# Two transformer blocks: gated recurrence, window, memory and latent attention, feed-forward

A Trainium2 kernel in Tile, and a series of changes to it. Each change is traced through the code, then its result is given.

The kernel keeps the residual as eight [128, 512] tiles `x` and passes it through a mixing phase, a memory attention, feed-forward networks and a second block. Many products use F32R high and low parts: `split` writes the two parts and `mm3` sums three matmuls in one PSUM bank. In the first mixing phase `gla_core`, `window` and `fillers` are generators, and a loop of 40 rounds advances them in turn, so that independent work for the engines is issued interleaved. Tiles of one tag share that tag's slots, often a single one, and a new tile gets its slot at its first write, after every access of the holder is done. `set_banks(pg=3, pc=4, po=1)` divides the eight PSUM banks among three tags in the same way.

## The inputs

The reference program's inputs, by name, type and shape:

~~~text
x: float32 [1, 512, 1024]
mem: float32 [1, 256, 1024]
positions: int32 [1, 512]
norm_mix: float32 [1, 1024]
w_in: float32 [1, 1024, 5376]
lower_bounds: float32 [2, 2, 512]
hg_norm: float32 [1, 512]
attn_sink: float32 [1, 8]
w_br_rec: float32 [1, 512, 1024]
w_br_att: float32 [1, 512, 1024]
w_mix_out: float32 [1, 1024, 1024]
norm_mem: float32 [1, 1024]
norm_mem_kv: float32 [1, 1024]
w_mem_q: float32 [1, 1024, 1024]
w_mem_kv: float32 [1, 1024, 2048]
w_mem_o: float32 [1, 1024, 1024]
norm_ffn: float32 [1, 1024]
w_up: float32 [1, 1024, 5632]
conv_w: float32 [1, 3, 2816]
conv_b: float32 [1, 2816]
w_down: float32 [1, 2816, 1024]
final_norm: float32 [1024]
ffn1_norm_2: float32 [2, 1024]
ffn1_w_gate_2: float32 [2, 1024, 2816]
ffn1_w_up_2: float32 [2, 1024, 2816]
ffn1_w_down_2: float32 [2, 2816, 1024]
mix_norm_2: float32 [2, 1024]
ffn2_norm_2: float32 [2, 1024]
ffn2_w_gate_2: float32 [2, 1024, 2816]
ffn2_w_up_2: float32 [2, 1024, 2816]
ffn2_w_down_2: float32 [2, 2816, 1024]
a_w_in_2: float32 [1, 1024, 1184]
a_q_a_norm_2: float32 [1, 384]
a_w_q_up_2: float32 [1, 384, 768]
a_kv_a_norm_2: float32 [1, 256]
a_w_kv_up_2: float32 [1, 256, 1024]
a_q_head_norm_2: float32 [1, 96]
a_k_head_norm_2: float32 [1, 96]
a_w_pool_2: float32 [1, 4, 128, 128]
a_pool_scale_2: float32 [1, 512]
a_w_out_2: float32 [1, 1024, 1024]
c_w_in_2: float32 [1, 1024, 3072]
c_conv_w_2: float32 [1, 3, 1024]
c_w_out_2: float32 [1, 1024, 1024]
~~~

## The kernel

This version passes the check below. Parts that the changes do not touch are left out, as marked.

~~~python
from contextlib import ExitStack
import numpy as np
import concourse.bass as bass
import concourse.tile as tile
from concourse import mybir
from concourse._compat import with_exitstack
F32 = mybir.dt.float32
F32R = mybir.dt.float32r
U8 = mybir.dt.uint8
I32 = mybir.dt.int32
AF = mybir.ActivationFunctionType
ALU = mybir.AluOpType
AX = mybir.AxisListType
S = 512
D = 1024
M = 256
NF = 22
HF = NF // 2
EPS = 1e-6
BIG = 3.0e38
TINY = 2.0 ** -60
LEVELS = (32, 16, 8, 4, 2, 1)
PCOLS = {}
# ... lines 24 to 33 left out
NPAR = _n
CCOLS = {}
# ... lines 36 to 39 left out
NCST = _n
NMSK = 32 * 5
def ts(i, n=128):
    return slice(i * n, (i + 1) * n)
@with_exitstack
def two_blocks(ctx: ExitStack, tc: tile.TileContext, a: dict, out: bass.AP, upto=99):
    nc = tc.nc
    one = ctx.enter_context(tc.tile_pool(name="one", bufs=1))
    wp = ctx.enter_context(tc.tile_pool(name="wp", bufs=3))
    tp = ctx.enter_context(tc.tile_pool(name="tp", bufs=3))
    phase = [one]
    def slot(tag, shape=(128, 512), dt=F32, pool=None):
        return (pool or one).tile(list(shape), dt, tag=tag, name=tag)
    def mslot(i):
        return phase[0].tile([128, 520], F32, tag=f"s{i}", name=f"s{i}")
    def tmp(n=512, dt=F32):
        return tp.tile([128, 520], dt, tag="tmp", name="tmp")[:, :n]
    def ctmp(n=512):
        return phase[0].tile([128, 512], F32, tag="ctmp", name="ctmp", bufs=3)[:, :n]
    pcount = [0]
    banks = [None, 0]
    def set_banks(**bufs):
        if banks[0] is not None:
            banks[0].__exit__(None, None, None)
        banks[0] = tc.tile_pool(name="pp", bufs=1, space=bass.MemoryType.PSUM, reuse_waits="tile")
        banks[1] = banks[0].__enter__()
        banks.append(bufs)
    ctx.callback(lambda: banks[0].__exit__(None, None, None))
    def bank(tag):
        bufs = banks[-1]
        tag = tag if tag in bufs else "pc" if "pc" in bufs else "pg"
        return banks[1].tile([128, 512], F32, tag=tag, name=tag, bufs=bufs[tag])
    def psum():
        return bank("pg")
    def cpsum():
        return bank("pc")
    def npsum():
        return bank("pn")
    def opsum():
        return bank("po")
    par = one.tile([128, NPAR], F32, name="par")
    cst = one.tile([128, NCST], F32, name="cst")
    msk = one.tile([128, NMSK], U8, name="msk")
    nc.sync.dma_start(par, a["par"])
    x = [one.tile([128, 512], F32, name=f"x{c}") for c in range(8)]
    def P(name, i, n=1):
        o = PCOLS[name] + i
        return par[:, o:o + n]
    def C(name, n, i=0):
        o = CCOLS[name] + i
        return cst[:, o:o + n]
# ... lines 91 to 93 left out
    def weights(src, n, view=None):
# ... lines 95 to 99 left out
        wr = pool.tile([128, 1024], F32, tag="wr" + sfx, name="wr", bufs=bufs + (sfx == ""))
        wh = pool.tile([128, 1024], F32R, tag="wh" + sfx, name="wh", bufs=bufs)
        wl = pool.tile([128, 1024], F32R, tag="wl" + sfx, name="wl", bufs=bufs)
# ... lines 103 to 105 left out
        return wh, wl
    def mm3(ps, lh, ll, rh, rl, first, last):
        nc.tensor.matmul(ps, lh, rh, start=first, stop=False)
        nc.tensor.matmul(ps, lh, rl, start=False, stop=False)
        nc.tensor.matmul(ps, ll, rh, start=False, stop=last)
    def split(src, ht, lt):
        nc.scalar.copy(ht, src)
        nc.vector.tensor_tensor(lt, src, ht.bitcast(F32), ALU.subtract)
    def split_g(src, g, ht, lt):
        nc.scalar.activation(ht, src, AF.Copy, scale=g)
        nc.vector.scalar_tensor_tensor(lt, src, g, ht.bitcast(F32), ALU.mult, ALU.subtract)
    def unit(w, n, kc, cols=128):
        return weights(w[n], kc * cols, lambda t: t.rearrange("p (k m) -> p k m", k=kc))
    def project(w, n, kc, ah, al, ps=None, cols=128, w0=None):
        wh, wl = unit(w, n, kc, cols) if w0 is None else w0
        ps = psum() if ps is None else ps
        for k in range(kc):
            mm3(ps, wh[:, ts(k, cols)], wl[:, ts(k, cols)], ah[k], al[k], k == 0, k == kc - 1)
        return ps
    def project2(w, n, kc, ah, al):
        wh, wl = weights(w[n:n + 2].rearrange("n p k m -> p n k m"), 2 * kc * 128,
                         lambda t: t.rearrange("p (n k m) -> p n k m", n=2, k=kc))
        res = []
        for j in range(2):
            ps = psum()
            for k in range(kc):
                o = ts(j * kc + k)
                mm3(ps, wh[:, o], wl[:, o], ah[k], al[k], k == 0, k == kc - 1)
            res.append(ps)
        return res
    class Acc:
        def __init__(self, tag):
            self.t = (phase[0] if tag == "acc2" else one).tile([128, 512], F32, tag=tag, name=tag, bufs=1)
            self.n = 0
        def add(self, src, scale=1.0, last=False, n=512, eng=None):
            if self.n == 0:
                nc.scalar.activation(self.t[:, :n], src, AF.Square, scale=scale)
            else:
                q = tmp(n)
                nc.scalar.activation(q, src, AF.Square, scale=scale)
                (nc.vector if last else eng or nc.gpsimd).tensor_tensor(self.t[:, :n], self.t[:, :n], q, ALU.add)
            self.n += 1
    def keep(n=4):
        keep.i = (keep.i + 1) % 8
        return one.tile([128, 8], F32, tag=f"kp{keep.i}", name="kp")[:, :n]
    keep.i = 0
    def small(n=8):
        return tp.tile([128, 16], F32, tag="sm", name="sm", bufs=12)[:, :n]
    mhalf = one.tile([128, 8], F32, name="mhalf")
    nc.vector.memset(mhalf, -0.5)
    def colsum(src, nt=4, rows=128, ps=None, o=0):
        r = rows if isinstance(rows, slice) else slice(0, rows)
        ps = npsum() if ps is None else ps
        for i in range(nt):
            nc.tensor.matmul(ps[:, o + i:o + i + 1], src[r, ts(i)], ones[r, 0:1], start=True, stop=True)
        return ps
    def rsqrt(ms, n):
        r = keep(n)
        nc.gpsimd.tensor_tensor(r, ms, mhalf[:, :n], ALU.pow)
        return r
    def rstd(src, width, nt=4, rows=128):
        ps = colsum(src, nt, rows)
        ms = small(nt)
        nc.vector.tensor_scalar(ms, ps[:, :nt], 1.0 / width, EPS, ALU.mult, ALU.add)
        return rsqrt(ms, nt)
    def spread_ps(col, nt=4):
        ps = npsum()
        for i in range(nt):
            nc.tensor.matmul(ps[:, ts(i)], col[:, i:i + 1].to_broadcast([128, 128]), ident, start=True, stop=True)
        return ps
    def spread(col, nt=4, tag="rb"):
        ps = spread_ps(col, nt)
        pool, bufs = (one, 2) if tag == "rb" else (phase[0], 1)
        rb = pool.tile([128, 512], F32, tag=tag, name=tag, bufs=bufs)[:, :nt * 128]
        nc.scalar.copy(rb, ps[:, :nt * 128])
        return rb
    xh = [None] * 8
    xl = [None] * 8
    def xtiles(c):
        xh[c] = slot(f"xh{c}", dt=F32R)
        xl[c] = slot(f"xl{c}", dt=F32R)
    class Prep:
        def __init__(self, gain, i0=0):
            self.gain, self.i0 = gain, i0
            self.acc = Acc("acc")
        def operand(self, c):
            xtiles(c)
            split_g(x[c], P(self.gain, self.i0 + c), xh[c], xl[c])
        def __call__(self, c):
            self.operand(c)
            self.acc.add(x[c], last=c == 7)
        def finish_col(self):
            self.col = rstd(self.acc.t, D)
        def finish_row(self):
            self.rb = spread(self.col)
    def hslot(i):
        return slot(f"hh{i}", dt=F32R), slot(f"hl{i}", dt=F32R)
    def residual(ps, c, rb=None, f=1.0):
        if rb is None:
            nc.vector.tensor_tensor(x[c], x[c], ps, ALU.add)
        else:
            t = tmp()
            nc.vector.scalar_tensor_tensor(t, ps, f, rb, ALU.mult, ALU.mult)
            nc.vector.tensor_tensor(x[c], x[c], t, ALU.add)
# ... lines 210 to 251 left out
    def dump():
        for c in range(8):
            nc.sync.dma_start(out[ts(c)], x[c])
    def steps(gen, n):
        for _ in range(n):
            if next(gen, gen) is gen:
                return
    mixers = tc.tile_pool(name="mix", bufs=1)
    phase[0] = mixers.__enter__()
    set_banks(pg=3, pc=4, po=1)
    QR, FZF, FZB, GR, QA, KA, VA, GTR, GTA = 0, 4, 8, 12, 16, 20, 21, 22, 30
# ... lines 263 to 282 left out
    prep.finish_row()
    rb, rcol = prep.rb, prep.col
    cos, sin = slot("hl6"), slot("hl7")
    ang, kq, ta = ctmp(), ctmp(), ctmp()
    nc.vector.tensor_copy(ang, posi)
    nc.vector.tensor_scalar(ang, ang, C("invf", 1), None, ALU.mult)
# ... lines 289 to 293 left out
    pi32 = float(np.float32(3.1415925))
    nc.vector.tensor_scalar(ang, ang, pi32, -pi32, ALU.min, ALU.max)
    nc.scalar.activation(ta, ang, AF.Abs)
    nc.vector.tensor_scalar(ta, ta, -1.0, float(np.pi / 2), ALU.mult, ALU.add)
# ... lines 298 to 300 left out
    lbt = one.tile([128, 32], F32, name="lbt")
    lb, fa, fb = lbt[:, 0:8], lbt[:, 8:16], lbt[:, 16:24]
    for d in range(2):
        l0, l1 = P("lower_bounds", 8 * d, 4), P("lower_bounds", 8 * d + 4, 4)
        mx, e0, e1 = small(4), small(4), small(4)
        nc.vector.tensor_tensor(mx, l0, l1, ALU.max)
        nc.vector.tensor_tensor(e0, l0, mx, ALU.subtract)
        nc.vector.tensor_tensor(e1, l1, mx, ALU.subtract)
        nc.scalar.activation(e0, e0, AF.Exp)
        nc.scalar.activation(e1, e1, AF.Exp)
# ... lines 311 to 315 left out
    tinyc = one.tile([128, 1], F32, name="tinyc")
    nc.vector.memset(tinyc, TINY)
    nsink = one.tile([128, 8], F32, name="nsink")
    nc.vector.tensor_scalar(nsink, P("attn_sink", 0, 8), -1.0, None, ALU.mult)
    scan = phase[0].tile([128, 520], F32, name="scan")
    nc.gpsimd.memset(scan, 1.0)
    nc.gpsimd.memset(scan.rearrange("p (c i) -> p c i", i=65)[:, :, 0:1], 0.0)
    SWAP = [(i + 8) % 16 if i < 16 else i for i in range(32)]
    def rotated(ps, dst):
        t, u = tmp(), tmp()
        nc.vector.tensor_tensor(t, ps, rb, ALU.mult)
        nc.vector.stream_shuffle(u, t, SWAP)
        nc.gpsimd.tensor_tensor(t, t, cos, ALU.mult)
        nc.vector.tensor_tensor(u, u, sin, ALU.mult)
        nc.vector.tensor_tensor(dst, t, u, ALU.add)
    va = slot("hl5")
    ka = slot("hl4", dt=F32R)
    rt = mslot(9)[:, :512]
    rotated(ps_ka, rt)
    qa = [(rt, ka, "hl6")]
    vt = tmp()
    nc.vector.tensor_tensor(vt, ps_va, rb, ALU.mult)
    ps = opsum()
    for i in range(4):
        nc.tensor.transpose(ps[:, ts(i)], vt[:, ts(i)], ident)
    nc.scalar.copy(va, ps)
    for c in range(4):
        rt = mslot(2 * c + 1)[:, :512]
        rotated(project(win, QA + c, 8, xh, xl), rt)
        qa.append((rt, slot(f"hl{c}", dt=F32R), f"hh{8 + c}"))
    mskf = ctmp(NMSK)
    nc.sync.dma_start(mskf, a["msk"])
    nc.vector.tensor_copy(msk, mskf)
    def gla_proj(h):
        b = h % 2
        q = mslot(b)[:, :512]
        t, u = tmp(), tmp()
        nc.vector.tensor_tensor(t, project(win, QR + h, 8, xh, xl), rb, ALU.mult)
        nc.scalar.activation(u, t, AF.Tanh, scale=0.5)
        nc.vector.scalar_tensor_tensor(q, u, 1.0, t, ALU.add, ALU.mult)
        nc.vector.tensor_scalar(q, q, float(0.5 * 128 ** -0.5), None, ALU.mult)
        res = [q]
        yield
        for d, z in ((0, FZF), (1, FZB)):
            t = tmp()
            nc.vector.tensor_tensor(t, project(win, z + h, 8, xh, xl), rb, ALU.mult)
            nc.scalar.activation(t, t, AF.Tanh, scale=0.5)
            i = 4 * d + h
            nc.vector.tensor_scalar(t, t, fa[:, i:i + 1], fb[:, i:i + 1], ALU.mult, ALU.add)
            k = mslot(2 + 2 * d + b)[:, :512]
            nc.vector.tensor_scalar(k, t, -1.0, 1.0, ALU.mult, ALU.add)
            cc = mslot(6 + 2 * d + b)
            cv = cc.rearrange("p (c i) -> p c i", i=65)
            nc.gpsimd.memset(cv[:, :, 0:1], 0.0)
            nc.scalar.activation(cv[:, :, 1:65], t.rearrange("p (c i) -> p c i", i=64), AF.Ln, bias=tinyc)
            nc.vector.tensor_tensor_scan(cc, scan, cc, 0.0, ALU.mult, ALU.add)
            res += [k, cv]
            if d == 1:
                heads[h] = res
            yield
    heads = {}
    def gx(dt=F32):
        return phase[0].tile([128, 512], dt, tag="gx", name="gx", bufs=4)
    def gla_core(h):
        q, kf, cf, kb, cb = heads[h]
        incf, incb = cf[:, :, 1:65], cb[:, :, 0:64]
        s4 = phase[0].tile([128, 2560], F32, tag="big", name="big")
        sd = s4.rearrange("p (a b) -> p a b", b=640)[:, :, 0:128]
        sb = phase[0].tile([128, 128], F32, tag="sb", name="sb", bufs=2)
        sb3 = sb.rearrange("p (a b) -> p a b", b=32)
        def blocks(lt, rt):
            ps = cpsum()
            for i in range(4):
                for j in range(4):
                    o = ts(4 * i + j, 32)
                    nc.tensor.matmul(ps[ts(j, 32), ts(i, 32)], lt[:, o], rt[:, o], start=True, stop=True)
            return ps[:, 0:128]
        ks = ctmp()
        nc.gpsimd.tensor_tensor(ks, kf, kb, ALU.add)
        nc.scalar.copy(sb, blocks(q, ks))
        yield
        for li, m in enumerate(LEVELS):
            nb = 32 // m
            sh = [128, 8, nb, m]
            ka_, qa_ = gx(), gx()
            half = lambda t, s: t.rearrange("p (c b t j) -> p c b t j", c=8, t=2, j=m)[:, :, :, s, :]
            flat = lambda t, s: t.rearrange("p (b t j) -> p b t j", t=2, j=m)[:, :, s, :]
            inner = lambda t, s: t.rearrange("p c (b t j) -> p c b t j", t=2, j=m)[:, :, :, s, :]
            bdf, bdb = [c[:, :, 0:64].rearrange("p c (b j) -> p c b j", j=2 * m)[:, :, :, m:m + 1].to_broadcast(sh)
                        for c in (cf, cb)]
            nc.gpsimd.tensor_tensor(half(ka_, 0), bdf, inner(incf, 0), ALU.subtract)
            nc.gpsimd.tensor_tensor(half(qa_, 1), inner(incf, 1), bdf, ALU.subtract)
            nc.gpsimd.tensor_tensor(half(ka_, 1), inner(incb, 1), bdb, ALU.subtract)
            nc.gpsimd.tensor_tensor(half(qa_, 0), bdb, inner(incb, 0), ALU.subtract)
            nc.scalar.activation(ka_, ka_, AF.Exp)
            nc.scalar.activation(qa_, qa_, AF.Exp)
# ... lines 412 to 414 left out
            if m == 32:
                ps = cpsum()
                for i in range(4):
                    for g in range(4):
                        r, cl = ts(4 * i + g, 32), ts(4 * i + (g ^ 1), 32)
                        nc.tensor.matmul(ps[ts(g, 32), ts(i, 32)], ka_[:, r], qa_[:, cl], start=True, stop=True)
                for g in range(4):
                    nc.scalar.copy(sd[ts(g, 32), :, ts(g ^ 1, 32)],
                                   ps[ts(g, 32), 0:128].rearrange("p (a b) -> p a b", b=32))
            else:
                mk = msk[:, ts(li - 1, 32)].unsqueeze(1).to_broadcast([128, 4, 32])
                nc.vector.copy_predicated(sb3, mk, blocks(ka_, qa_).rearrange("p (a b) -> p a b", b=32))
# ... lines 427 to 430 left out
        for d, k, cv, inc in ((0, kf, cf, incf), (1, kb, cb, incb)):
            ex = phase[0].tile([128, 16], F32, tag="ex", name="ex", bufs=2)
            nc.gpsimd.memset(ex, 0.0)
            t1 = cv[:, :, 64]
            nc.vector.tensor_copy(ex[:, 0:8:4], t1[:, 1:8:4])
# ... lines 436 to 442 left out
            nc.scalar.activation(ex, ex, AF.Exp)
            ea, eb = gx(), gx()
            nc.scalar.activation(v3(ea), inc, AF.Exp)
            nc.gpsimd.tensor_tensor(v3(eb), cv[:, :, 64:65].to_broadcast([128, 8, 64]), inc, ALU.subtract)
            nc.scalar.activation(eb, eb, AF.Exp)
            qc, kc = (ea, eb) if d == 0 else (eb, ea)
            nc.vector.tensor_tensor(qc, qc, q, ALU.mult)
            nc.vector.tensor_tensor(kc, kc, k, ALU.mult)
            side.append((kc, qc))
            exs.append(ex)
            yield
        ps = cpsum()
        for i in range(4):
            for d in range(2):
                kc, qc = side[d]
                r, cl = (0, 64) if d == 0 else (64, 0)
                nc.tensor.matmul(ps[r:r + 64, ts(i, 64)], kc[:, i * 128 + r:i * 128 + r + 64],
                                 qc[:, i * 128 + cl:i * 128 + cl + 64], start=True, stop=True)
        for r, cl in ((0, 64), (64, 0)):
            nc.scalar.copy(sd[r:r + 64, :, cl:cl + 64], ps[r:r + 64, 0:256].rearrange("p (a b) -> p a b", b=64))
        yield
        for w, eo in ((128, 0), (256, 8)):
            nb = 512 // (2 * w)
            nbank = 1 if w == 128 else 2
            v4 = lambda t: t.rearrange("p (b t c i) -> p b t c i", b=nb, t=2, i=64)
            pss = [None, None]
            if w == 128:
                pss = [cpsum()] * 2
            for d in range(2):
                kc, qc = side[d]
                first, second = (kc, qc) if d == 0 else (qc, kc)
                xx = ctmp()
                ev = exs[d][:, eo:eo + 8].rearrange("p (b t c) -> p b t c", b=nb, t=2).unsqueeze(4)
                for s, srcs in ((0, first), (1, second)):
                    for bb in range(nb):
                        nc.vector.tensor_tensor(
                            v4(xx)[:, bb, s], v4(srcs)[:, bb, s],
                            ev[:, bb, s].to_broadcast([128, w // 64, 64]), ALU.mult)
                if w == 128:
                    for bb in range(2):
                        ko, qo = (2 * bb, 2 * bb + 1) if d == 0 else (2 * bb + 1, 2 * bb)
                        nc.tensor.matmul(pss[0][:, ts(2 * bb + d)], xx[:, ts(ko)], xx[:, ts(qo)],
                                         start=True, stop=True)
                else:
                    ps = cpsum()
                    ko, qo = (0, 1) if d == 0 else (1, 0)
                    for r in range(2):
                        nc.tensor.matmul(ps[:, ts(r, 256)], xx[:, ts(2 * ko + r)], xx[:, ts(qo, 256)],
                                         start=True, stop=True)
                    o = 2 * ko * 512 + qo * 256
                    nc.scalar.copy(bass.AP(s4.tensor, s4.offset + o, [s4.ap[0], [512, 2], [1, 256]]),
                                   ps.rearrange("p (a b) -> p a b", b=256))
            if w == 128:
                nc.scalar.copy(bass.AP(s4.tensor, s4.offset + 128, [s4.ap[0], [1280, 2], [384, 2], [1, 128]]),
                               pss[0].rearrange("p (a d b) -> p a d b", a=2, d=2))
            yield
        for j in range(4):
            nc.scalar.copy(sd[ts(j, 32), :, ts(j, 32)], sb[ts(j, 32)].rearrange("p (a b) -> p a b", b=32))
        po = cpsum()
        for i in range(4):
            nc.tensor.matmul(po, vr[i][:, ts(h)], s4[:, ts(i, 512)], start=i == 0, stop=i == 3)
        sq = ctmp()
        nc.scalar.activation(sq, po, AF.Square)
        nc.vector.scalar_tensor_tensor(gs[h], po, P("hg_norm", h), gs[h], ALU.mult, ALU.mult)
        rc = rstd(sq, 128)
        yield
        pr = spread_ps(rc)
        nc.vector.scalar_tensor_tensor(gs[h], gs[h], 0.5, pr, ALU.mult, ALU.mult)
        yield
    def softmax_tail(p, offs, den, extra=None):
        rd = small(4)
        if extra is not None:
            nc.vector.tensor_tensor(den, den, extra, ALU.add)
        nc.vector.reciprocal(rd, den)
        for i in range(4):
            o0, o1 = offs[i], offs[i + 1]
            nc.vector.tensor_scalar(p[:, o0:o1], p[:, o0:o1], rd[:, i:i + 1], None, ALU.mult)
    def ptile():
        return phase[0].tile([128, 1280], F32, tag="p", name="p", bufs=2)
    def hcols(n=4):
        return [phase[0].tile([128, 4], F32, tag="hc", name="hc", bufs=8) for _ in range(n)]
    woffs = (0, 256, 640, 1024, 1280)
    def window():
        for c in range(4):
            pts = []
            for half in range(2):
                hd = c + 4 * half
                rows = ts(half, 64)
                p = ptile()
                nm, mx, den, es = hcols(4)
                for i in range(4):
                    lo, hi = max(0, i - 1), min(4, i + 2)
                    n = (hi - lo) * 128
                    sc = cpsum()
                    o = slice(lo * 128, hi * 128)
                    mm3(sc[:, :n], *[t[rows, ts(i)] for t in qa[c]], ka[rows, o], kal[rows, o], True, True)
                    if i in (1, 2):
                        sv = sc[:, :512].rearrange("p (a b) -> p a b", b=256)[:, :, 0:128]
                        mv = C("wm", 256).rearrange("p (a b) -> p a b", b=128)
                    else:
                        sv = sc[:, 128:256] if i == 0 else sc[:, 0:128]
                        mv = C("wm", 128, 128) if i == 0 else C("wm", 128)
                    nc.vector.tensor_tensor(sv, sv, mv, ALU.min)
                    nc.vector.tensor_reduce(mx[:, i:i + 1], sc[:, :n], AX.X, ALU.max)
                    nc.vector.tensor_scalar(nm[:, i:i + 1], mx[:, i:i + 1], -0.125, nsink[:, hd:hd + 1],
                                            ALU.mult, ALU.min)
                    nc.scalar.activation(p[:, woffs[i]:woffs[i] + n], sc[:, :n], AF.Exp, bias=nm[:, i:i + 1],
                                         scale=0.125, accum_out=den[:, i:i + 1])
                    yield
                nc.scalar.activation(es, nm, AF.Exp, bias=P("attn_sink", hd))
                softmax_tail(p, woffs, den, es)
                pts.append(p)
            po = opsum()
            def values(i, pbs):
                lo, hi = max(0, i - 1), min(4, i + 2)
                for j in range(hi - lo):
                    for half in range(2):
                        o = (lo + j) * 128 + 64 * half
                        nc.tensor.matmul(po[ts(half, 64), ts(i)], va[:, o:o + 64], pbs[half][:, ts(j)],
                                         start=j == 0, stop=j == hi - lo - 1)
            prev = None
            for i in range(4):
                n = min(4, i + 2) - max(0, i - 1)
                pbs = []
                for half, p in enumerate(pts):
                    pt = cpsum()
                    for j in range(n):
                        nc.tensor.transpose(pt[:, ts(j)], p[:, woffs[i] + j * 128:woffs[i] + j * 128 + 128], ident)
                    pb = slot(f"hh{4 + i % 2 * 2 + half}")
                    nc.scalar.copy(pb[:, :n * 128], pt[:, :n * 128])
                    pbs.append(pb)
                if prev is not None:
                    values(*prev)
                prev = i, pbs
                yield
            values(*prev)
            t = slot(f"hh{8 + c}")
            nc.scalar.copy(t, po)
            oa.append(t)
            yield
    oa, sgr, sga, gs = [], [], [], []
    def gate(c, base, dst, tag):
        t = slot(tag)
        nc.vector.tensor_tensor(t, project(win, base + c, 8, xh, xl), rb, ALU.mult)
        nc.scalar.activation(t, t, AF.Tanh, scale=0.5)
        dst.append(t)
    def swish2(c):
        t, u = slot(f"hl{8 + c}"), tmp()
        nc.vector.tensor_tensor(t, project(win, GR + c, 8, xh, xl), rb, ALU.mult)
        nc.scalar.activation(u, t, AF.Tanh, scale=0.5)
        nc.vector.scalar_tensor_tensor(t, u, 1.0, t, ALU.add, ALU.mult)
        gs.append(t)
    wgen = window()
    vps = [psum(), psum(), psum(), opsum()]
    for k2 in range(4):
        wh, wl = weights(a["w_in_v"][0][:, 2 * k2:2 * k2 + 2], 1024, lambda t: t.rearrange("p (k m) -> p k m", m=512))
        for kk in range(2):
            k = 2 * k2 + kk
            for i in range(4):
                nc.tensor.matmul(vps[i], xh[k][:, ts(i)], wh[:, ts(kk, 512)], start=k == 0, stop=False)
                nc.tensor.matmul(vps[i], xl[k][:, ts(i)], wh[:, ts(kk, 512)], start=False, stop=False)
                nc.tensor.matmul(vps[i], xh[k][:, ts(i)], wl[:, ts(kk, 512)], start=False, stop=k == 7)
    vr = []
    for i in range(4):
        v = mslot(10 + i)[:, :512]
        nc.scalar.activation(v, vps[i], AF.Copy, scale=rcol[:, i:i + 1])
        vr.append(v)
    for i, (rt, h, tag) in enumerate(qa):
        qa[i] = h, slot(tag, dt=F32R)
        split(rt, *qa[i])
    ka, kal = qa.pop(0)
    pg = gla_proj(0)
    for _ in range(3):
        steps(pg, 1)
        steps(wgen, 4)
    def fillers():
        for h in range(4):
            swish2(h)
            yield
            if h < 3:
                g = gla_proj(h + 1)
                for _ in range(3):
                    steps(g, 1)
                    yield
            if h < 2:
                for c in range(4):
                    gate(4 * h + c, GTR, sgr, f"hh{4 * h + c}")
                    yield
        for c in range(8):
            gate(c, GTA, sga, f"hl{c}")
            yield
    def cores():
        for h in range(4):
            yield from gla_core(h)
    fill, core = fillers(), cores()
    next(fill)
    for n in range(40):
        steps(core, 2)
        if n < 19:
            steps(wgen, 5)
        if n == 19:
            steps(wgen, 99)
        steps(fill, 1)
    yh, yl = [], []
    for c, t in enumerate(oa):
        h, l = slot(f"xh{c}", dt=F32R), slot(f"xl{c}", dt=F32R)
        split(t, h, l)
        yh.append(h)
        yl.append(l)
    for c in range(0, 8, 2):
        for j, ps in enumerate(project2(a["w_br_att"], c, 4, yh[:4], yl[:4])):
            nc.vector.scalar_tensor_tensor(sga[c + j], sga[c + j], 1.0, ps, ALU.add, ALU.mult)
    for c, t in enumerate(gs):
        h, l = slot(f"xh{4 + c}", dt=F32R), slot(f"xl{4 + c}", dt=F32R)
        split(t, h, l)
        yh.append(h)
        yl.append(l)
    kmh, kml = [], []
    macc = Acc("acc2")
    for c2 in range(4):
        t = mslot(c2)[:, :512]
        nc.sync.dma_start(t.rearrange("p (k m) -> p k m", k=2),
                          a["mem"][c2 * 256:(c2 + 1) * 256].rearrange("(k p) m -> p k m", p=128))
        h, l = hslot(8 + c2)
        for j in range(2):
            c = 2 * c2 + j
            o = ts(j, 256)
            split_g(t[:, o], P("norm_mem_kv", c), h[:, o], l[:, o])
            macc.add(t[:, o], n=256, last=c == 7)
            kmh.append(h[:, o])
            kml.append(l[:, o])
    mh, ml = [], []
    for c in range(0, 8, 2):
        for j, ps in enumerate(project2(a["w_br_rec"], c, 4, yh[4:], yl[4:])):
            t = sgr[c + j]
            nc.vector.scalar_tensor_tensor(t, t, 1.0, ps, ALU.add, ALU.mult)
            u = tmp()
            (nc.vector if c == 6 else nc.gpsimd).tensor_tensor(u, t, sga[c + j], ALU.add)
            h, l = hslot(c + j)
            split_g(u, 0.5, h, l)
            mh.append(h)
            ml.append(l)
    prep = Prep("norm_mem")
    for c in range(8):
        if c == 0:
            kcol = rstd(macc.t, D, nt=2)
        if c == 2:
            krb = spread(kcol, nt=2, tag="rb2")
        residual(project(a["w_mix_out"], c, 8, mh, ml), c)
        prep(c)
    if upto == 1:
        dump()
        mixers.__exit__(None, None, None)
        return
    def rslot(i):
        return phase[0].tile([128, 520], F32R, tag=f"s{i}", name=f"s{i}")[:, :512]
    km = []
    for c in range(8):
        if c % 2 == 0:
            kh, kl = rslot(4 + c // 2), slot(f"hl{c}", dt=F32R)
        ps = psum()
        project(a["w_mem_k"], c, 8, kmh, kml, ps=ps[:, :256])
        t, o = tmp(256), ts(c % 2, 256)
        nc.vector.tensor_tensor(t, ps[:, :256], krb, ALU.mult)
        split(t, kh[:, o], kl[:, o])
        km.append((kh[:, o], kl[:, o]))
    vm = [[None, None], [None, None]]
    vml = phase[0].tile([128, 2560], F32R, tag="big", name="big")
    def mem_values(nn):
        vps = [psum() for _ in range(2)]
        for k2 in range(4):
            wh, wl = weights(a["w_mem_v"][nn][:, 2 * k2:2 * k2 + 2], 1024,
                             lambda t: t.rearrange("p (k m) -> p k m", m=512))
            for kk in range(2):
                k = 2 * k2 + kk
                for i in range(2):
                    nc.tensor.matmul(vps[i], kmh[k][:, ts(i)], wh[:, ts(kk, 512)], start=k == 0, stop=False)
                    nc.tensor.matmul(vps[i], kml[k][:, ts(i)], wh[:, ts(kk, 512)], start=False, stop=False)
                    nc.tensor.matmul(vps[i], kmh[k][:, ts(i)], wl[:, ts(kk, 512)], start=False, stop=k == 7)
            if k2 < 3:
                yield
        for i in range(2):
            vh, vl = rslot(8 + 2 * nn + i), vml[:, ts(2 * nn + i, 512)]
            split_g(vps[i], kcol[:, i:i + 1], vh, vl)
            vm[nn][i] = (vh, vl)
        yield
    moffs = (0, 256, 512, 768, 1024)
    oh, ol, qm = [], [], []
    def mem_q(c):
        t, h, l = tmp(), rslot(c % 4), slot(f"hh{c}", dt=F32R)
        nc.vector.tensor_tensor(t, project(a["w_mem_q"], c, 8, xh, xl), prep.rb, ALU.mult)
        split(t, h, l)
        qm.append((h, l))
    def mem_head(hd):
        p = ptile()
        nm, den = hcols(2)
        for i in range(4):
            sc = cpsum()
            for j in range(2):
                h, l = qm[2 * hd + j]
                mm3(sc[:, :256], h[:, ts(i)], l[:, ts(i)], *km[2 * hd + j], j == 0, j == 1)
            nc.vector.tensor_reduce(nm[:, i:i + 1], sc[:, :256], AX.X, ALU.max)
            nc.vector.tensor_scalar(nm[:, i:i + 1], nm[:, i:i + 1], -0.0625, None, ALU.mult)
            nc.scalar.activation(p[:, ts(i, 256)], sc[:, :256], AF.Exp, bias=nm[:, i:i + 1], scale=0.0625,
                                 accum_out=den[:, i:i + 1])
            if i % 2:
                yield
        softmax_tail(p, moffs, den)
        yield
        pts = []
        for mt in range(2):
            pt = cpsum()
            for i in range(4):
                nc.tensor.transpose(pt[:, ts(i)], p[:, i * 256 + mt * 128:i * 256 + mt * 128 + 128], ident)
            pb = gx(F32R), gx(F32R)
            split(pt, *pb)
            pts.append(pb)
            yield
        for j in range(2):
            col = hd * 256 + j * 128
            po = cpsum()
            for mt in range(2):
                mm3(po, *[v[:, ts(col % 512 // 128)] for v in vm[col // 512][mt]], *pts[mt], mt == 0, mt == 1)
            h, l = hslot(2 * hd + j)
            split(po, h, l)
            oh.append(h)
            ol.append(l)
            yield
    prep.finish_col()
    steps(mem_values(0), 99)
    prep.finish_row()
    mem_q(0)
    mem_q(1)
    def fillers():
        for c in range(2, 5):
            mem_q(c)
            yield
        g = mem_values(1)
        for _ in range(2):
            steps(g, 2)
            yield
        for c in range(5, 8):
            mem_q(c)
            yield
    fill = fillers()
    for hd in range(4):
        g = mem_head(hd)
        while True:
            if next(g, g) is g:
                break
            if next(g, g) is g:
                break
            steps(fill, 1)
    prep = Prep("norm_ffn")
    for c in range(8):
        residual(project(a["w_mem_o"], c, 8, oh, ol), c)
        prep(c)
    if upto == 2:
# ... lines 801 to 804 left out
    class Prep2(Prep):
        def __init__(self):
            self.acc = Acc("acc")
            self.acc2 = Acc("acc2")
            self.gg = one.tile([128, 8], F32, name="gg")
            nc.vector.tensor_tensor(self.gg, P("final_norm", 0, 8), P("ffn1_norm_2", 0, 8), ALU.mult)
        def __call__(self, c):
            xtiles(c)
            split_g(x[c], self.gg[:, c:c + 1], xh[c], xl[c])
            self.acc.add(x[c], last=c == 7)
            self.acc2.add(x[c], scale=P("final_norm", c), last=c == 7)
        def finish_col(self):
            self.r1 = r1 = rstd(self.acc.t, D)
            ps = colsum(self.acc2.t)
            ms = small(4)
            nc.vector.tensor_tensor(ms, r1, r1, ALU.mult)
            nc.vector.tensor_tensor(ms, ms, ps[:, :4], ALU.mult)
            nc.vector.tensor_scalar(ms, ms, 1.0 / D, EPS, ALU.mult, ALU.add)
            self.col = keep(4)
            nc.vector.tensor_tensor(self.col, r1, rsqrt(ms, 4), ALU.mult)
        def finish_row(self):
            self.rb = spread(self.col)
            rb1 = spread(self.r1, tag="rb2")
            for c in range(8):
                nc.vector.scalar_tensor_tensor(x[c], x[c], P("final_norm", c), rb1, ALU.mult, ALU.mult)
    def network():
        pool = tc.tile_pool(name="net", bufs=1, reuse_waits="tile")
        phase[0] = extra[0] = pool.__enter__()
        set_banks(pg=7, pn=1)
        return pool
    def network_end(pool):
        pool.__exit__(None, None, None)
        extra[0] = None
# ... lines 838 to 854 left out
    mixers = tc.tile_pool(name="mix2", bufs=1, reuse_waits="tile")
# ... lines 856 to 862 left out
    def latent(n0, nch, gname, tags, accname):
        hs, ls = [], []
        acc = Acc(accname)
        for c in range(nch):
            ps = project(zw, n0 + c, 8, xh, xl)
            h = slot(tags[2 * c], dt=F32R, pool=None if tags[2 * c][0] == "h" else phase[0])
            l = slot(tags[2 * c + 1], dt=F32R, pool=None if tags[2 * c][0] == "h" else phase[0])
            split_g(ps, P(gname, c), h, l)
            acc.add(ps, last=True)
            hs.append(h)
            ls.append(l)
        return hs, ls, acc
    def lat_col(acc, width):
        ps = colsum(acc.t)
        ms = small(4)
        nc.vector.tensor_tensor(ms, r1sq, ps[:, :4], ALU.mult)
        nc.vector.tensor_scalar(ms, ms, 1.0 / width, EPS, ALU.mult, ALU.add)
        c = keep(4)
        nc.vector.tensor_tensor(c, r1, rsqrt(ms, 4), ALU.mult)
        return c
# ... lines 883 to 941 left out
    def q_proj(hd):
        ps = psum()
        project(a["a_w_q_up_2"], hd, 3, qh_, ql_, ps=ps)
        sq = gx()
        nc.scalar.activation(sq[0:96], ps[0:96], AF.Square)
        t = mslot((1, 2, 3)[hd % 3])[:, :512]
        nc.vector.scalar_tensor_tensor(t, ps, P("qh", 0), tq, ALU.mult, ALU.mult)
        qt[hd], sqs[hd] = t, [sq]
    def k_proj(pr):
        ps = project(a["a_w_kv_k_2"], pr, 2, kvh, kvl)
        for half in range(2):
            hd = 2 * pr + half
            t = mslot((11, 12, 13, 14)[hd % 4])[:, :512]
            nc.vector.tensor_tensor(t[0:64], ps[ts(half, 64)], kvb[ts(half, 64)], ALU.mult)
            sq = gx()
            nc.scalar.activation(sq[0:64], t[0:64], AF.Square)
            kt[hd] = t
            sqs[hd, 1] = sq
    def norm_col(hd):
        pc = colsum(sqs[hd][0], rows=96)
        colsum(sqs[hd, 1], rows=64, ps=pc, o=4)
        ms = small(8)
        nc.vector.tensor_tensor(ms[:, 0:4], qcol2, pc[:, 0:4], ALU.mult)
        nc.vector.tensor_tensor(ms[:, 4:8], pc[:, 4:8], krs, ALU.add)
        nc.vector.tensor_scalar(ms, ms, 1.0 / 96, EPS, ALU.mult, ALU.add)
        rr = phase[0].tile([128, 8], F32, tag="rr", name="rr", bufs=4)
        nc.gpsimd.tensor_tensor(rr, ms, mhalf[:, :8], ALU.pow)
        qs[hd] = rr
    def norm_row(hd):
        rr = qs[hd]
        c = phase[0].tile([128, 4], F32, tag="qs", name="qs", bufs=4)
        nc.vector.tensor_tensor(c, rr[:, 0:4], qcol, ALU.mult)
        nc.vector.tensor_scalar(c, c, float(96 ** -0.5), None, ALU.mult)
        qs[hd] = c
        pk = spread_ps(rr[:, 4:8])
        t = kt[hd]
        nc.vector.scalar_tensor_tensor(t[0:64], t[0:64], P("kh", 0)[0:64], pk[0:64], ALU.mult, ALU.mult)
        nc.vector.tensor_tensor(t[up], kr[up], pk[up], ALU.mult)
    ath, atl = [None] * 8, [None] * 8
    soft = {}
    def score(hd, i):
        if hd not in soft:
            soft[hd] = (phase[0].tile([128, 1280], F32, tag="p", name="p", bufs=3), *hcols(2))
        p, nm, den = soft[hd]
        n = (i + 1) * 128
        sc = cpsum()
        nc.tensor.matmul(sc[:, :n], qt[hd][:, ts(i)], kt[hd][:, :n], start=True, stop=True)
        nc.vector.tensor_tensor(sc[:, ts(i)], sc[:, ts(i)], C("wm", 128, 128), ALU.min)
        nc.vector.tensor_reduce(nm[:, i:i + 1], sc[:, :n], AX.X, ALU.max)
        nc.vector.tensor_scalar(nm[:, i:i + 1], nm[:, i:i + 1], qs[hd][:, i:i + 1], -1.0, ALU.mult, ALU.mult)
        nc.scalar.activation(p[:, coffs[i]:coffs[i] + n], sc[:, :n], AF.Exp, bias=nm[:, i:i + 1],
                             scale=qs[hd][:, i:i + 1], accum_out=den[:, i:i + 1])
# ... lines 994 to 1013 left out
    def pool_out(g):
        wph, wpl = weights(a["a_w_pool_2"][:, g], 128)
        ps = psum()
        mm3(ps, wph[:, :128], wpl[:, :128], *pool_in[g], True, True)
        ath[g], atl[g] = hslot(g)
        split_g(ps, P("a_pool_scale_2", g), ath[g], atl[g])
# ... lines 1020 to 1110 left out
    def last(c):
        nc.sync.dma_start(out[ts(c)], x[c])
    ffn(prep, a["ffn2_w_gate_2"], a["ffn2_w_up_2"], NF, NF, a["ffn2_w_down_2"][1], 0.5, last)
    network_end(net)
def _fm(w):
    k, n = w.shape
    return np.ascontiguousarray(w.reshape(k // 128, 128, n // 128, 128).transpose(2, 1, 0, 3))
def _mv(w):
    k, n = w.shape
    return np.ascontiguousarray(w.reshape(k // 128, 128, n // 512, 512).transpose(2, 1, 0, 3))
# ... lines 1121 to 1123 left out
    def put(name, v):
        v = np.asarray(v, f)
        cst[:, CCOLS[name]:CCOLS[name] + v.shape[1]] = v
# ... lines 1127 to 1156 left out
    def put(name, v):
        v = v.reshape(-1, 128).T
        par[:, PCOLS[name]:PCOLS[name] + v.shape[1]] = v
# ... lines 1160 to 1201 left out
def kernel(**inputs):
    import concourse.bacc as bacc
    from concourse.bass_utils import run_bass_kernel_spmd
    arrays = _layout(inputs)
    nc = bacc.Bacc("TRN2", target_bir_lowering=False, num_devices=1, dynamic_dma_scratch_size=1024)
    aps = {k: nc.dram_tensor(f"in_{k}", v.shape, mybir.dt.from_np(v.dtype), kind="ExternalInput").ap()
           for k, v in arrays.items()}
    out = nc.dram_tensor("out_x", (D, S), F32, kind="ExternalOutput").ap()
    with tile.TileContext(nc) as tc:
        two_blocks(tc, aps, out)
    res = run_bass_kernel_spmd(nc, [{f"in_{k}": v for k, v in arrays.items()}], core_ids=[0])
    return np.ascontiguousarray(res.results[0]["out_x"].T)[None]
~~~

## The check

Each version is built for the chip and then run in the instruction-level simulator with its race detector on. The run must end, and the outputs must be finite and agree with the reference within bounds. A version can fail by a data race (a PSUM bank conflict among them), a semaphore race, a deadlock, NaN or inf, wrong values, a read of memory that it has not written, or a refusal by the build. The simulator fills memory that was never written with NaN and refuses most reads of bytes that still belong to an earlier tile. Tile gives a tile its slot at its first write; tiles of one tag take their slots in the order in which the code first writes them, while other ready work may be reordered; a deadlock over slots is found when the kernel is built.

## Change 1, to the kernel above

~~~diff
--- before.py
+++ after.py
@@ -328,21 +328,19 @@
         nc.gpsimd.tensor_tensor(t, t, cos, ALU.mult)
         nc.vector.tensor_tensor(u, u, sin, ALU.mult)
         nc.vector.tensor_tensor(dst, t, u, ALU.add)
-    va = slot("hl5")
-    ka = slot("hl4", dt=F32R)
-    rt = mslot(9)[:, :512]
-    rotated(ps_ka, rt)
-    qa = [(rt, ka, "hl6")]
+    ka, va = slot("hl4"), slot("hl5")
+    rotated(ps_ka, ka)
     vt = tmp()
     nc.vector.tensor_tensor(vt, ps_va, rb, ALU.mult)
     ps = opsum()
     for i in range(4):
         nc.tensor.transpose(ps[:, ts(i)], vt[:, ts(i)], ident)
     nc.scalar.copy(va, ps)
+    qa = []
     for c in range(4):
-        rt = mslot(2 * c + 1)[:, :512]
-        rotated(project(win, QA + c, 8, xh, xl), rt)
-        qa.append((rt, slot(f"hl{c}", dt=F32R), f"hh{8 + c}"))
+        q = slot(f"hl{c}")
+        rotated(project(win, QA + c, 8, xh, xl), q)
+        qa.append(q)
     mskf = ctmp(NMSK)
     nc.sync.dma_start(mskf, a["msk"])
     nc.vector.tensor_copy(msk, mskf)
@@ -534,8 +532,8 @@
                     lo, hi = max(0, i - 1), min(4, i + 2)
                     n = (hi - lo) * 128
                     sc = cpsum()
-                    o = slice(lo * 128, hi * 128)
-                    mm3(sc[:, :n], *[t[rows, ts(i)] for t in qa[c]], ka[rows, o], kal[rows, o], True, True)
+                    nc.tensor.matmul(sc[:, :n], qa[c][rows, ts(i)], ka[rows, lo * 128:hi * 128],
+                                     start=True, stop=True)
                     if i in (1, 2):
                         sv = sc[:, :512].rearrange("p (a b) -> p a b", b=256)[:, :, 0:128]
                         mv = C("wm", 256).rearrange("p (a b) -> p a b", b=128)
@@ -553,29 +551,23 @@
                 softmax_tail(p, woffs, den, es)
                 pts.append(p)
             po = opsum()
-            def values(i, pbs):
+            for i in range(4):
                 lo, hi = max(0, i - 1), min(4, i + 2)
+                n = (hi - lo) * 128
+                pbs = []
+                for p in pts:
+                    pt = cpsum()
+                    for j in range(hi - lo):
+                        nc.tensor.transpose(pt[:, ts(j)], p[:, woffs[i] + j * 128:woffs[i] + j * 128 + 128], ident)
+                    pb = ctmp()
+                    nc.scalar.copy(pb[:, :n], pt[:, :n])
+                    pbs.append(pb)
+                yield
                 for j in range(hi - lo):
                     for half in range(2):
                         o = (lo + j) * 128 + 64 * half
                         nc.tensor.matmul(po[ts(half, 64), ts(i)], va[:, o:o + 64], pbs[half][:, ts(j)],
                                          start=j == 0, stop=j == hi - lo - 1)
-            prev = None
-            for i in range(4):
-                n = min(4, i + 2) - max(0, i - 1)
-                pbs = []
-                for half, p in enumerate(pts):
-                    pt = cpsum()
-                    for j in range(n):
-                        nc.tensor.transpose(pt[:, ts(j)], p[:, woffs[i] + j * 128:woffs[i] + j * 128 + 128], ident)
-                    pb = slot(f"hh{4 + i % 2 * 2 + half}")
-                    nc.scalar.copy(pb[:, :n * 128], pt[:, :n * 128])
-                    pbs.append(pb)
-                if prev is not None:
-                    values(*prev)
-                prev = i, pbs
-                yield
-            values(*prev)
             t = slot(f"hh{8 + c}")
             nc.scalar.copy(t, po)
             oa.append(t)
@@ -607,10 +599,6 @@
         v = mslot(10 + i)[:, :512]
         nc.scalar.activation(v, vps[i], AF.Copy, scale=rcol[:, i:i + 1])
         vr.append(v)
-    for i, (rt, h, tag) in enumerate(qa):
-        qa[i] = h, slot(tag, dt=F32R)
-        split(rt, *qa[i])
-    ka, kal = qa.pop(0)
     pg = gla_proj(0)
     for _ in range(3):
         steps(pg, 1)
@@ -639,7 +627,7 @@
     for n in range(40):
         steps(core, 2)
         if n < 19:
-            steps(wgen, 5)
+            steps(wgen, 4)
         if n == 19:
             steps(wgen, 99)
         steps(fill, 1)
@@ -676,10 +664,11 @@
         for j, ps in enumerate(project2(a["w_br_rec"], c, 4, yh[4:], yl[4:])):
             t = sgr[c + j]
             nc.vector.scalar_tensor_tensor(t, t, 1.0, ps, ALU.add, ALU.mult)
+            nc.gpsimd.tensor_tensor(t, t, sga[c + j], ALU.add)
             u = tmp()
-            (nc.vector if c == 6 else nc.gpsimd).tensor_tensor(u, t, sga[c + j], ALU.add)
+            nc.scalar.activation(u, t, AF.Copy, scale=0.5)
             h, l = hslot(c + j)
-            split_g(u, 0.5, h, l)
+            split(u, h, l)
             mh.append(h)
             ml.append(l)
     prep = Prep("norm_mem")
~~~

The change makes window attention use single fp32 matmuls instead of F32R high/low pairs, moves `pbs` into `ctmp` without deferred `values`, steps `wgen` by 4, and halves the merged branches in a separate activation. Two things are to be checked: whether the three `ctmp` slots suffice while `pbs` stays live across a `yield` among `gla_core`'s `ctmp` tiles, and whether `window` finishes with `hl0` to `hl7` before `gate` rewrites them.

Tag `ctmp` has `bufs=3`. Each trip over `i` in `window` fills two tiles by `nc.scalar.copy(pb[:, :n], pt[:, :n])`, and the matmuls into `po` read them after the `yield`. In that gap `gla_core` may write `ks`, `xx` or `sq`; the printed matmuls that read each stand ahead of its next `yield`. The `po` matmuls need `va` and `pbs` but no later `ctmp` tile, so two slots plus one suffice.

For each `c`, `window` yields 8 + 4 + 1 = 13 times, 52 in all. Twelve calls precede the loop, and four per round reach 52 in round 9. The first `gate(c, GTA, sga, f"hl{c}")` is step 22 of `fillers`; round `n` takes step `n` + 2, so it falls in round 20. All reads of `hl0` to `hl5` are issued by then, and `rotated` last reads `hl6` and `hl7` before `wgen` exists.

In the merge, `nc.scalar.activation(u, t, AF.Copy, scale=0.5)` last reads the `hh` tile before `split(u, h, l)` needs its slot.

Verdict: it passes the check.

Result: the version passed the check.

## Change 2, on top of change 1

~~~diff
--- before.py
+++ after.py
@@ -372,8 +372,8 @@
                 heads[h] = res
             yield
     heads = {}
-    def gx(dt=F32):
-        return phase[0].tile([128, 512], dt, tag="gx", name="gx", bufs=4)
+    def gx():
+        return phase[0].tile([128, 512], F32, tag="gx", name="gx", bufs=4)
     def gla_core(h):
         q, kf, cf, kb, cb = heads[h]
         incf, incb = cf[:, :, 1:65], cb[:, :, 0:64]
@@ -683,20 +683,15 @@
         dump()
         mixers.__exit__(None, None, None)
         return
-    def rslot(i):
-        return phase[0].tile([128, 520], F32R, tag=f"s{i}", name=f"s{i}")[:, :512]
     km = []
     for c in range(8):
         if c % 2 == 0:
-            kh, kl = rslot(4 + c // 2), slot(f"hl{c}", dt=F32R)
+            kt = mslot(4 + c // 2)[:, :512]
         ps = psum()
         project(a["w_mem_k"], c, 8, kmh, kml, ps=ps[:, :256])
-        t, o = tmp(256), ts(c % 2, 256)
-        nc.vector.tensor_tensor(t, ps[:, :256], krb, ALU.mult)
-        split(t, kh[:, o], kl[:, o])
-        km.append((kh[:, o], kl[:, o]))
+        nc.vector.tensor_tensor(kt[:, ts(c % 2, 256)], ps[:, :256], krb, ALU.mult)
+        km.append(kt[:, ts(c % 2, 256)])
     vm = [[None, None], [None, None]]
-    vml = phase[0].tile([128, 2560], F32R, tag="big", name="big")
     def mem_values(nn):
         vps = [psum() for _ in range(2)]
         for k2 in range(4):
@@ -711,25 +706,23 @@
             if k2 < 3:
                 yield
         for i in range(2):
-            vh, vl = rslot(8 + 2 * nn + i), vml[:, ts(2 * nn + i, 512)]
-            split_g(vps[i], kcol[:, i:i + 1], vh, vl)
-            vm[nn][i] = (vh, vl)
+            v = mslot(8 + 2 * nn + i)[:, :512]
+            nc.scalar.activation(v, vps[i], AF.Copy, scale=kcol[:, i:i + 1])
+            vm[nn][i] = v
         yield
     moffs = (0, 256, 512, 768, 1024)
     oh, ol, qm = [], [], []
     def mem_q(c):
-        t, h, l = tmp(), rslot(c % 4), slot(f"hh{c}", dt=F32R)
-        nc.vector.tensor_tensor(t, project(a["w_mem_q"], c, 8, xh, xl), prep.rb, ALU.mult)
-        split(t, h, l)
-        qm.append((h, l))
+        q = mslot(c % 4)[:, :512]
+        nc.vector.tensor_tensor(q, project(a["w_mem_q"], c, 8, xh, xl), prep.rb, ALU.mult)
+        qm.append(q)
     def mem_head(hd):
         p = ptile()
         nm, den = hcols(2)
         for i in range(4):
             sc = cpsum()
             for j in range(2):
-                h, l = qm[2 * hd + j]
-                mm3(sc[:, :256], h[:, ts(i)], l[:, ts(i)], *km[2 * hd + j], j == 0, j == 1)
+                nc.tensor.matmul(sc[:, :256], qm[2 * hd + j][:, ts(i)], km[2 * hd + j], start=j == 0, stop=j == 1)
             nc.vector.tensor_reduce(nm[:, i:i + 1], sc[:, :256], AX.X, ALU.max)
             nc.vector.tensor_scalar(nm[:, i:i + 1], nm[:, i:i + 1], -0.0625, None, ALU.mult)
             nc.scalar.activation(p[:, ts(i, 256)], sc[:, :256], AF.Exp, bias=nm[:, i:i + 1], scale=0.0625,
@@ -743,15 +736,16 @@
             pt = cpsum()
             for i in range(4):
                 nc.tensor.transpose(pt[:, ts(i)], p[:, i * 256 + mt * 128:i * 256 + mt * 128 + 128], ident)
-            pb = gx(F32R), gx(F32R)
-            split(pt, *pb)
+            pb = gx()
+            nc.scalar.copy(pb, pt)
             pts.append(pb)
             yield
         for j in range(2):
             col = hd * 256 + j * 128
             po = cpsum()
             for mt in range(2):
-                mm3(po, *[v[:, ts(col % 512 // 128)] for v in vm[col // 512][mt]], *pts[mt], mt == 0, mt == 1)
+                nc.tensor.matmul(po, vm[col // 512][mt][:, col % 512:col % 512 + 128], pts[mt],
+                                 start=mt == 0, stop=mt == 1)
             h, l = hslot(2 * hd + j)
             split(po, h, l)
             oh.append(h)
~~~

The change keeps the memory attention's keys, values, queries and transposed probabilities as single F32 tiles and replaces their `mm3` triples with single matmuls, dropping `rslot`, `vml` and the `dt` argument of `gx`. Two things are to be checked: whether `mem_head` issues its last read of `qm[c]` before `mem_q(c + 4)` writes the same `mslot`, and whether each accumulation over `j` or `mt` starts and stops once over matching slices.

`mem_q(c)` writes tag `s0` to `s3` by `c % 4`. `mem_head` reads its two queries in the loop over `i`, which ends with its second `yield`. It yields seven times, and the driving loop calls `steps(fill, 1)` after calls 2, 4 and 6, so each head allows three steps. Steps 1 to 3 are `mem_q(2)` to `mem_q(4)`, steps 4 and 5 are `mem_values(1)`, and steps 6 to 8 are `mem_q(5)` to `mem_q(7)`. `mem_q(4)` thus follows head 0's reads of `qm[0]`, `mem_q(5)` falls in head 1, and `mem_q(6)` and `mem_q(7)` fall in head 2, after head 1's reads. Each old tile is freed by reads already issued.

The score pair writes `sc[:, :256]` with `start=j == 0, stop=j == 1`, and the value pair writes all of `po` with `start=mt == 0, stop=mt == 1`. Each pair has its own bank and one unchanged output slice. `col` is a multiple of 128, so `col % 512:col % 512 + 128` is the 128-column block belonging to `j`. Both sums have exactly two terms.

Verdict: it passes the check.

Result: the version passed the check.

## Change 3, to the kernel above

~~~diff
--- before.py
+++ after.py
@@ -478,13 +478,15 @@
                         nc.vector.tensor_tensor(
                             v4(xx)[:, bb, s], v4(srcs)[:, bb, s],
                             ev[:, bb, s].to_broadcast([128, w // 64, 64]), ALU.mult)
+                ps = cpsum()
                 if w == 128:
                     for bb in range(2):
                         ko, qo = (2 * bb, 2 * bb + 1) if d == 0 else (2 * bb + 1, 2 * bb)
-                        nc.tensor.matmul(pss[0][:, ts(2 * bb + d)], xx[:, ts(ko)], xx[:, ts(qo)],
-                                         start=True, stop=True)
+                        nc.tensor.matmul(ps[:, ts(bb)], xx[:, ts(ko)], xx[:, ts(qo)], start=True, stop=True)
+                    o = 128 if d == 0 else 512
+                    nc.scalar.copy(bass.AP(s4.tensor, s4.offset + o, [s4.ap[0], [1280, 2], [1, 128]]),
+                                   ps[:, :256].rearrange("p (a b) -> p a b", b=128))
                 else:
-                    ps = cpsum()
                     ko, qo = (0, 1) if d == 0 else (1, 0)
                     for r in range(2):
                         nc.tensor.matmul(ps[:, ts(r, 256)], xx[:, ts(2 * ko + r)], xx[:, ts(qo, 256)],
@@ -492,10 +494,7 @@
                     o = 2 * ko * 512 + qo * 256
                     nc.scalar.copy(bass.AP(s4.tensor, s4.offset + o, [s4.ap[0], [512, 2], [1, 256]]),
                                    ps.rearrange("p (a b) -> p a b", b=256))
-            if w == 128:
-                nc.scalar.copy(bass.AP(s4.tensor, s4.offset + 128, [s4.ap[0], [1280, 2], [384, 2], [1, 128]]),
-                               pss[0].rearrange("p (a d b) -> p a d b", a=2, d=2))
-            yield
+                yield
         for j in range(4):
             nc.scalar.copy(sd[ts(j, 32), :, ts(j, 32)], sb[ts(j, 32)].rearrange("p (a b) -> p a b", b=32))
         po = cpsum()
~~~

The change gives each direction `d` its own `cpsum` bank and copy into `s4` for `w == 128`, and moves the `yield` inside the loop over `d`. Two things are to be checked: whether the two strided copies at offsets 128 and 512 fill the same blocks of `s4` as the single copy did, and whether the 80 core steps still carry `gla_core` through all four heads.

The removed copy wrote from offset 128 with stride 1280 over `a` and 384 over `d`: blocks 128, 512, 1408 and 1792. With `o = 128 if d == 0 else 512` and stride 1280, the new copies write 128 and 1408 for `d == 0`, then 512 and 1792 for `d == 1`. `ps[:, ts(bb)]` puts product `bb` in column block `bb`, and `ps[:, :256]` reads just those two. Each offset equals 512 `ko` + 128 `qo`, so the same four blocks are filled. The `pss` bank is never written and takes no slot.

The loops over `w` and `d` now yield four times. With one yield after `sb`, two for `side`, one after the 64-wide copies and two at the end, the printed yields are 10 per head. The 80 calls give each head 20. Six trips over `LEVELS`, taken at one yield each (the lines that end a trip are left out), make 16 per head and 64 in all. The last head therefore writes its `gs` tile inside the 40 rounds, before the `split` of `gs`.

Verdict: it passes the check.

Result: the version passed the check.

## Change 4, on top of change 1

~~~diff
--- before.py
+++ after.py
@@ -328,8 +328,11 @@
         nc.gpsimd.tensor_tensor(t, t, cos, ALU.mult)
         nc.vector.tensor_tensor(u, u, sin, ALU.mult)
         nc.vector.tensor_tensor(dst, t, u, ALU.add)
-    ka, va = slot("hl4"), slot("hl5")
-    rotated(ps_ka, ka)
+    va = slot("hl5")
+    ka = slot("hl4", dt=F32R)
+    kt = ctmp()
+    rotated(ps_ka, kt)
+    nc.scalar.copy(ka, kt)
     vt = tmp()
     nc.vector.tensor_tensor(vt, ps_va, rb, ALU.mult)
     ps = opsum()
@@ -338,9 +341,12 @@
     nc.scalar.copy(va, ps)
     qa = []
     for c in range(4):
-        q = slot(f"hl{c}")
-        rotated(project(win, QA + c, 8, xh, xl), q)
-        qa.append(q)
+        t, h, l = tmp(), slot(f"hl{c}", dt=F32R), slot(f"hh{8 + c}", dt=F32R)
+        rotated(project(win, QA + c, 8, xh, xl), t)
+        split(t, h, l)
+        qa.append((h, l))
+    kal = slot("hl6", dt=F32R)
+    nc.vector.tensor_tensor(kal, kt, ka.bitcast(F32), ALU.subtract)
     mskf = ctmp(NMSK)
     nc.sync.dma_start(mskf, a["msk"])
     nc.vector.tensor_copy(msk, mskf)
@@ -532,8 +538,8 @@
                     lo, hi = max(0, i - 1), min(4, i + 2)
                     n = (hi - lo) * 128
                     sc = cpsum()
-                    nc.tensor.matmul(sc[:, :n], qa[c][rows, ts(i)], ka[rows, lo * 128:hi * 128],
-                                     start=True, stop=True)
+                    o = slice(lo * 128, hi * 128)
+                    mm3(sc[:, :n], *[t[rows, ts(i)] for t in qa[c]], ka[rows, o], kal[rows, o], True, True)
                     if i in (1, 2):
                         sv = sc[:, :512].rearrange("p (a b) -> p a b", b=256)[:, :, 0:128]
                         mv = C("wm", 256).rearrange("p (a b) -> p a b", b=128)
~~~

The change splits the window attention's rotated queries and keys into F32R high and low tiles as they are produced, and computes the scores with `mm3`. Two things are to be checked: whether every read of `cos` in `hl6` is issued before `kal` is first written there, and whether three `tmp` slots hold the two temporaries of `rotated` plus its destination until `split` has read it.

`cos` lies in `hl6`, and its printed reader is `nc.gpsimd.tensor_tensor(t, t, cos, ALU.mult)` in `rotated`. `rotated` is called once for `kt` and four times in the loop over `c`. The line that writes `kal` under the same tag stands after that loop, so all five reads are issued ahead of it and none depends on `kal`. `kt` keeps one of three `ctmp` slots until that subtraction and is freed by it.

A slot is taken at the first write, so the order in tag `tmp` is the `t` of `rotated`, its `u`, then the destination. The final addition holds all three: two inputs and one output, in `bufs=3`. It frees two, and the two instructions of `split(t, h, l)` free the third before the next destination is needed. `split` writes only tags `hl{c}` and `hh{8 + c}`, so it waits for no `tmp` tile.

The `oa` tile under `hh{8 + c}` is written after both halves' scores have read the low query there. `mm3` receives high and low pairs in its argument order.

Verdict: it passes the check.

Result: the version passed the check.

## Change 5, on top of change 1

~~~diff
--- before.py
+++ after.py
@@ -718,7 +718,7 @@
     moffs = (0, 256, 512, 768, 1024)
     oh, ol, qm = [], [], []
     def mem_q(c):
-        t, h, l = tmp(), rslot(c % 4), slot(f"hh{c}", dt=F32R)
+        t, h, l = tmp(), rslot(c % 4), slot(f"hh{8 + c % 4}", dt=F32R)
         nc.vector.tensor_tensor(t, project(a["w_mem_q"], c, 8, xh, xl), prep.rb, ALU.mult)
         split(t, h, l)
         qm.append((h, l))
~~~

The change places the low half of each memory query in `hh8` to `hh11`, by `c % 4`, instead of in `hh{c}`. Two things are to be checked: whether the last reads of the `kmh` tiles in `hh8` to `hh11` can complete before `mem_q` needs those slots, and whether `mem_head` issues its reads of `qm[c]` before `mem_q(c + 4)` takes the same tag.

`kmh` lies in `hh8` to `hh11`, two chunks per tile and one slot per tag. Its matmul readers are the `w_mem_k` projections, `mem_values(0)` and `mem_values(1)`. The last is issued from `fillers`, after `mem_q(0)` to `mem_q(4)`.

`mem_q(0)`, `mem_q(1)` and `mem_q(2)` each write `t`; then the subtraction in `split` needs `hh8`, `hh9` or `hh10`, still held by `kmh`. Each `t` stays live: three of three `tmp` slots. `mem_q(3)` and `mem_q(4)` finish their matmuls but have no slot for `t`, so each keeps a `pg` bank: two of three. In `mem_values(1)`, `vps[0]` takes the third bank and `vps[1]` gets none. Its matmuls still have to read `kmh`. So `hh8` waits for those matmuls, they wait for `pg`, `pg` waits for `tmp`, and `tmp` waits for `hh8`.

At the second place, `mem_head(0)` issues its score reads in two calls, and `mem_q(4)` is the third step of `fill`. That order is right, but the circle through `kmh` already stops the schedule.

Verdict: it deadlocks.

Result: the version deadlocked.

~~~text
DeadlockException: Deadlock detected!
Tile hh8_4657 (needed by I-4691, InstTensorTensor from kernel.py::113) is waiting for a slot of tag 'hh8' (without tag= or offset=, a tile's tag is its name) of pool 'one' (bufs=1); all of that tag's slots are held by hh8_3703.
Tile hh9_4694 (needed by I-4728, InstTensorTensor from kernel.py::113) is waiting for a slot of tag 'hh9' (without tag= or offset=, a tile's tag is its name) of pool 'one' (bufs=1); all of that tag's slots are held by hh9_3715.
Tile hh10_4774 (needed by I-4808, InstTensorTensor from kernel.py::113) is waiting for a slot of tag 'hh10' (without tag= or offset=, a tile's tag is its name) of pool 'one' (bufs=1); all of that tag's slots are held by hh10_3729.
[cut]
~~~
